# A change to a kernel

A Trainium2 kernel in raw Bass. Each change is traced through the code before it is run; then its result is given, and at the end why.

## The inputs

From the reference program:

~~~python
D_MODEL = 1024
BATCH = 1
SEQ = 256
DEPTH = 2
CTX_LEN = 256
GRID_W = 64
EPS = 1e-6
ROPE_THETA = 10000.0
Q_BLOCK = 128
M_HEADS = 4
M_DH = 96
M_WIDTH = M_HEADS * M_DH
M_CHUNK = 64
M_CONV = 3
A_HEADS = 6
A_KV = 2
A_DH = 64
A_WIDTH = A_HEADS * A_DH
L_HEADS = 4
L_NOPE = 64
L_ROPE = 32
L_QK = L_NOPE + L_ROPE
L_DV = 64
L_QRANK = 256
L_KVRANK = 128
L_WIDTH = L_HEADS * L_DV
MIX_WIDTH = M_WIDTH + A_WIDTH + L_WIDTH
IN_SIZES = (M_WIDTH, M_WIDTH, M_WIDTH, M_WIDTH, 4 * M_HEADS,
            A_WIDTH, A_KV * A_DH, A_KV * A_DH,
            L_QRANK, L_KVRANK, L_ROPE)
IN_WIDTH = sum(IN_SIZES)
D_FF = 3584
N_EXPERTS = 8
TOP_K = 2
F32 = jnp.float32
kernel_name = 'hybrid_mlstm_gqa_mla_prefix_dit'
_drawn_inputs = setup_inputs
def setup_inputs(seed: int = 0) -> dict:
    key = jax.random.key(seed)
    ks = iter(jax.random.split(key, 32))
    def nrm(shape, scale):
        return jax.random.normal(next(ks), shape, F32) * scale
    def gain(shape):
        return 1.0 + nrm(shape, 0.1)
    nd = (DEPTH + 1) // 2
    nm = DEPTH // 2
    d = D_MODEL
    gate_offset = jnp.tile(jnp.repeat(jnp.array([0.0, 3.0], F32), M_HEADS), 2)
    return {
        'x': nrm((BATCH, SEQ, d), 1.0),
        'c': nrm((BATCH, d), 1.0),
        'ctx': nrm((BATCH, CTX_LEN, d), 1.0),
        'c_ctx': nrm((d,), 1.0),
        'mod_w': nrm((DEPTH, d, 6 * d), 0.5 * d ** -0.5),
        'mod_b': nrm((DEPTH, 6 * d), 0.01),
        'norm_mix': gain((DEPTH, d)),
        'norm_ffn': gain((DEPTH, d)),
        'w_in': nrm((DEPTH, d, IN_WIDTH), d ** -0.5),
        'm_conv': nrm((DEPTH, M_CONV, 2 * M_WIDTH), M_CONV ** -0.5),
        'm_gate_b': gate_offset + nrm((DEPTH, 4 * M_HEADS), 0.5),
        'm_norm': gain((DEPTH, M_WIDTH)),
        'a_qnorm': gain((DEPTH, A_DH)),
        'a_knorm': gain((DEPTH, A_DH)),
        'l_cq_norm': gain((DEPTH, L_QRANK)),
        'l_ckv_norm': gain((DEPTH, L_KVRANK)),
        'l_wuq': nrm((DEPTH, L_QRANK, L_HEADS * L_QK), L_QRANK ** -0.5),
        'l_wukv': nrm((DEPTH, L_KVRANK, L_HEADS * (L_NOPE + L_DV)), L_KVRANK ** -0.5),
        'l_qnorm': gain((DEPTH, L_QK)),
        'l_knorm': gain((DEPTH, L_QK)),
        'w_out': nrm((DEPTH, MIX_WIDTH, d), MIX_WIDTH ** -0.5),
        'ffn_wg': nrm((nd, d, D_FF), d ** -0.5),
        'ffn_wu': nrm((nd, d, D_FF), d ** -0.5),
        'ffn_wd': nrm((nd, D_FF, d), D_FF ** -0.5),
        'moe_router': nrm((nm, d, N_EXPERTS), d ** -0.5),
        'moe_wg': nrm((nm, N_EXPERTS, d, D_FF), d ** -0.5),
        'moe_wu': nrm((nm, N_EXPERTS, d, D_FF), d ** -0.5),
        'moe_wd': nrm((nm, N_EXPERTS, D_FF, d), D_FF ** -0.5),
    }
def setup_inputs(seed=0):
    import zlib
    import numpy as np
    out = dict(_drawn_inputs(seed))
    spreads = {}
    factors = {'mod_b': 3.657,
     'm_norm': 2.774,
     'a_qnorm': 8.0,
     'a_knorm': 8.0,
     'l_cq_norm': 8.0,
     'l_ckv_norm': 6.788,
     'l_qnorm': 8.0,
     'l_knorm': 8.0}
    for name, (base, spread) in spreads.items():
        noise = np.random.default_rng([zlib.crc32(name.encode()), seed]).standard_normal(out[name].shape)
        drawn = base * np.exp(spread * noise) if base else spread * noise
        out[name] = jnp.asarray(drawn.astype(out[name].dtype))
    for name, factor in factors.items():
        out[name] = (out[name] * factor).astype(out[name].dtype)
    return out
~~~

## The kernel

This version passes the check below. Parts that the changes do not touch are left out, as marked.

~~~python
from contextlib import ExitStack
import numpy as np
import concourse.bass as bass
from concourse import mybir
F32 = mybir.dt.float32
F32R = mybir.dt.float32r
I32 = mybir.dt.int32
U32 = mybir.dt.uint32
ALU = mybir.AluOpType
ACT = mybir.ActivationFunctionType
AX = mybir.AxisListType
P = 128
NT = 4
TOK = NT * P
D = 1024
KT = D // P
EPS = 1e-6
DEPTH = 2
MH, MD = 4, 96
MW = MH * MD
AH, AKV, AD = 6, 2, 64
LH, NOPE, ROPE = 4, 64, 32
LQK = NOPE + ROPE
QRANK, KVRANK = 256, 128
FF = 3584
NE = 8
FS = 512
# ... lines 28 to 30 left out
SLOT = 4 * 512
PAIRS = 3
C_ID, C_SEL, C_MF, C_MB = 0, 128, 640, 1024
C_COSA, C_SINA, C_COSL, C_SINL = 1408, 1536, 1664, 1728
# ... lines 35 to 41 stand in the diff
    for h in range(4):
        c[h, C_SEL + h * P:C_SEL + (h + 1) * P] = 1
    t, s = np.arange(P)[:, None], np.arange(P)[None, :]
    c[:, C_MF + 128:C_MF + 256] = np.where(s <= t, 0, NEG)
# ... lines 46 to 49 left out
    rows, cols = (tok // 64).astype(np.float32), (tok % 64).astype(np.float32)
    for dim, cc, cs in ((AD, C_COSA, C_SINA), (ROPE, C_COSL, C_SINL)):
        nf = dim // 4
        inv = (np.float32(10000.0) ** (-np.arange(nf, dtype=np.float32) / np.float32(nf))).astype(np.float32)
        ar, ac = rows[:, None] * inv, cols[:, None] * inv
# ... lines 55 to 67 left out
        self.at = {}
    def add(self, name, bank):
        self.at[name] = (bank, self.count[bank])
        self.count[bank] += 1
# ... lines 72 to 74 left out
    att = [("A", h, t) for t in query_tiles(layer) for h in range(AH + LH)]
# ... lines 76 to 85 left out
def plan_banks():
    plan = BankPlan()
    for i in range(12):
        plan.add(("mod", 0, i), i % 2)
        if i:
            plan.add(("modT", 0, i - 1), 2 + (i - 1) % 2)
    plan.add(("modT", 0, 11), 3)
    pieces = modulation_pieces()
    for L in range(DEPTH):
        for k in range(KT):
            plan.add(("norm", L, "a", k), k % 4)
        for h in range(8):
            plan.add(("conv", L, h), (h + 4) % 8)
# ... lines 99 to 116 stand in the diff
                plan.add((part, L, unit), b)
            if L == 0 and unit in pieces:
                i = pieces[unit]
                if i < 12:
                    plan.add(("mod", 1, i), 3)
                if i:
                    plan.add(("modT", 1, i - 1), 4)
        gs = (0, 1) if L == 0 else (1,)
        for k in range(KT):
            plan.add(("outT", L, k), k % 4)
        for g in gs:
            for half in range(2):
                plan.add(("gateA", L, g, half), 4 + half)
# ... lines 130 to 172 left out
def build(nc, a, consts, out):
    plan = plan_banks()
# ... lines 175 to 178 left out
    with ExitStack() as ctx:
# ... lines 180 to 182 left out
        def sem(name):
            if name not in sems:
                sems[name] = ctx.enter_context(nc.semaphore(name))
            return sems[name]
# ... lines 187 to 191 left out
        def over(name, under, at, shape):
            return nc.alloc_sbuf_tensor_at(name, shape, F32R, offset=places[under] + 4 * at)
        ring = placed_sb("ring", [P, RING * SLOT])
        spare = placed_sb("spare", [P, SLOT])
        mix = placed_sb("mix", [P, 7 * SLOT])
        X = sb("X", [P, NT, D])
# ... lines 198 to 201 left out
        gains = sb("gains", [P, DEPTH, G_END])
        scr = placed_sb("scr", [P, 2048])
# ... lines 204 to 210 left out
        def view(t, at, *dims):
            n = int(np.prod(dims))
            v = t[:, at:at + n]
            if len(dims) == 1:
                return v
            if len(dims) == 2:
                return v.rearrange("p (a b) -> p a b", a=dims[0])
            return v.rearrange("p (a b c) -> p a b c", a=dims[0], b=dims[1])
        PMO = view(mix, 0, NT, 400)
        PG = view(mix, 1600, NT, 512)
        PAVCQ = view(mix, 3648, NT, 384)
        PCKV = view(mix, 5184, NT, 160)
        PMV = view(mix, 5824, NT, 384)
        QK = view(mix, 7360, 8, TOK)
        GT = view(mix, 11456, 4, TOK)
# ... lines 226 to 232 left out
        CT = view(hT, 1024, 3, TOK)
        PA = view(hT, 1024, 2, 512)
# ... lines 235 to 237 left out
        WT = view(hT, 3584, 512)
        PTM = view(mix, 1600, 512)
        XN = view(bigA, 0, NT, D)
        OROW = XN
        QR = view(bigA, 0, NT, LH, LQK)
        KR = view(bigA, 1536, NT, LH, LQK)
        rows_f = view(bigA, 3072, 2, 512)
        rows_b = view(hT, 2560, 2, 512)
        MT = view(bigB, 0, 8, TOK)
# ... lines 247 to 253 stand in the diff
        GM = view(bigA, 0, 2, P)
        SM = view(bigA, 256, 2, P)
        SMT = view(bigA, 512, 2, P)
        GBC_F = view(hT, 0, 2, D)
        SQ = view(scr, 0, NT, 512)
        SIL = view(scr, 0, 2, 512)
        H = view(scr, 1024, 512)
        SILF = view(scr, 0, NT, 512)
        MODROW = view(scr, 0, 2, 512)
        MODB = view(scr, 1024, 2, 512)
# ... lines 264 to 270 stand in the diff
        XTH, XTL = TH[:, 2:4, :].rearrange("p a (b c) -> p (a b) c", c=P), TL[:, 2:4, :].rearrange("p a (b c) -> p (a b) c", c=P)
        at_small = [0]
        def tiny(n):
# ... lines 274 to 277 left out
        cqG = tiny(6).rearrange("p (l k) -> p l k", l=2)
        ss, rs = tiny(8), tiny(4)
        gss = tiny(48)
        grs = tiny(48)
        nmax, rsum, rinv = tiny(1), tiny(4), tiny(1)
        den = tiny(2)
        dabs = tiny(2)
        stab = tiny(64).rearrange("p (k t h) -> p k t h", k=4, t=4)
        LG = tiny(16).rearrange("p (t e) -> p t e", t=2)
        RT = tiny(64).rearrange("p (k e) -> p k e", k=8)
        MX, IDXF = tiny(8), tiny(4)
# ... lines 289 to 292 left out
        OH = view(scr, 0, 2, 8)
        bank = [ctx.enter_context(nc.psum_tensor(f"bank{b}", [P, 512], F32)) for b in range(8)]
# ... lines 295 to 299 left out
        def take_out(eng, name):
            b, n = plan.at[name]
            eng.wait_ge(bank_full[b], n + 1)
            return bank[b], bank_free[b]
        def evacuated(eng, name):
            b, n = plan.at[name]
            eng.wait_ge(bank_free[b], n + 1)
# ... lines 307 to 321 left out
        def load(src, nk, n, last, pair=None):
# ... lines 323 to 337 left out
        for L in range(DEPTH):
# ... lines 339 to 384 left out
        def moe_src(e, tile):
# ... lines 386 to 388 left out
            if m == "d":
                src = w[bass.ds(e * FF + FS * j, FS), 512 * c:512 * (c + 1)]
            else:
                src = w[bass.ds(e * D + 512 * c, 512), FS * j:FS * (j + 1)]
# ... lines 393 to 405 left out
        def round_tile(act, hi, raw):
            act.activation(hi, raw, ACT.Copy).then_inc(split_hi, 1)
# ... lines 408 to 456 left out
        def modulated(eng, to, o, L, w, k, g0):
            shift, scale = (0, 1) if w == "a" else (3, 4)
            for g in range(g0, 2):
                cols = slice(256 * g, 256 * (g + 1))
                sc, sh = modT[:, L, scale, k, g:g + 1], modT[:, L, shift, k, g:g + 1]
                if eng is nc.scalar:
                    ins = eng.activation(to[:, cols], o[:, cols], ACT.Identity, scale=sc, bias=sh)
                else:
                    ins = eng.tensor_scalar(to[:, cols], o[:, cols], sc, sh, ALU.mult, ALU.add)
# ... lines 466 to 469 left out
        def _(sp):
            def fill(n):
                slot, src, nk, w = loads[n]
                if n >= RING:
                    is_free(sp, freed[n - RING])
                sp.dma_start(slot_ap(slot, nk, w), src).then_inc(slot_full[slot], 16)
# ... lines 476 to 478 left out
            with sp.Fori(1, NJ) as j:
                for i in range(6):
                    slot = (ffn_from + i) % RING
                    sp.wait_ge(split_lo, (j - 1) * 6 + (starts["ffn"] + i + 1))
                    if i < 4:
                        src = (wg, wu)[i // 2][512 * (i % 2):512 * (i % 2 + 1), bass.ds(j * FS, FS)]
                    else:
                        src = wd[bass.ds(j * FS, FS), 512 * (i % 2):512 * (i % 2 + 1)]
                    sp.dma_start(slot_ap(slot, 4, 512), src.rearrange("(k p) n -> p k n", p=P)).then_inc(slot_full[slot], 16)
# ... lines 488 to 507 left out
            over = overflow(sp)
            with sp.If(over > 0):
                experts(1)
            for t in range(2):
                sp.wait_ge(sem("out_row_ready"), t + 1)
                sp.dma_start(out[0, t * P:(t + 1) * P, :], X[:, 2 + t, :]).then_inc(sem("stored"), 16)
            sp.wait_ge(sem("stored"), 32)
        @block.gpsimd
        def _(pool):
            with nc.allow_non_contiguous_dma("small parameters"):
# ... lines 518 to 524 left out
                for L in range(DEPTH):
                    pool.dma_start(cqG[:, L, 0:2], a["l_cq_norm"][L].rearrange("(k p) -> p k", p=P)).then_inc(sem("params_loaded"), 16)
                    pool.dma_start(cqG[:, L, 2:3], a["l_ckv_norm"][L].rearrange("(k p) -> p k", p=P)).then_inc(sem("params_loaded"), 16)
                    for at, name, n in ((G_M, "m_norm", MW), (G_AQ, "a_qnorm", AD), (G_AK, "a_knorm", AD),
                                        (G_LQ, "l_qnorm", LQK), (G_LK, "l_knorm", LQK), (G_GB, "m_gate_b", 16)):
                        pool.dma_start(gains[:, L, at:at + n], a[name][L].partition_broadcast(P)).then_inc(sem("params_loaded"), 16)
# ... lines 531 to 546 left out
        def _(pe):
# ... lines 548 to 567 left out
            def product(name):
                b, n = plan.at[name]
                if n:
                    pe.wait_ge(bank_free[b], n)
                return bank[b], bank_full[b]
# ... lines 573 to 600 left out
            def project(L):
# ... lines 602 to 615 left out
                for s, (_, n) in enumerate(ROWS_OF_W):
                    rows_product([("proj", L, s, t) for t in range(NT)], range(NT), n)
            def rows_product(names, ts, n):
                banks = [product(name) for name in names]
                for half in range(2):
                    w = split_tile()
                    for t, (o, full) in zip(ts, banks):
                        for k in range(4):
                            mm = three(o[:, 0:n], features(4 * half + k, slice(t * P, (t + 1) * P)),
                                       (w[0][:, k, :], w[1][:, k, :]), half + k == 0, half + k == 4)
                        if half:
                            mm.then_inc(full, 1)
# ... lines 628 to 633 stand in the diff
                    for t in range(NT):
                        mm = pe.transpose(o[0:4, t * P:(t + 1) * P], src[:, t, :], ident)
                    mm.then_inc(full, 1)
                pe.wait_ge(sem(f"gqa_ready{L}"), 1)
                for g in range(4):
                    o, full = product(("gqaT", L, g))
# ... lines 640 to 661 stand in the diff
                    for k in range(2):
                        mm = pe.matmul(o[:, 0:LH * LQK], CT[:, k, t * P:(t + 1) * P], wq[:, k, :], start=k == 0, stop=k == 1)
# ... lines 664 to 669 stand in the diff
                    for t in range(NT):
                        mm = pe.transpose(o[0:LQK, t * P:(t + 1) * P], (QR if g < 4 else KR)[:, t, g % 4, :], ident)
                    mm.then_inc(full, 1)
            def heads(L):
                for g in range(4):
                    evacuated(pe, ("gqaT", L, g))
                for g in range(8):
                    evacuated(pe, ("mlaH", L, g))
                pe.wait_ge(sem(f"qk_ready{L}"), 2)
                def scores(u):
                    kind, h, t = u
                    nk = 256 if t < 2 else TOK
                    rows = slice(t * P, (t + 1) * P)
                    if kind == "A":
# ... lines 684 to 692 left out
                    for i, (part, mask) in enumerate((("CF", C_MF), ("CB", C_MB))):
# ... lines 694 to 697 left out
                        pe.matmul(o[:, nk - 256:nk], ident, cst[:, m0:m0 + 256], start=False, stop=True).then_inc(full, 1)
                    o, full = product(("S", L, u))
                    pe.matmul(o[:, 0:nk], QK[0:MD, h, rows], QK[0:MD, 4 + h, 0:nk], start=True, stop=True).then_inc(full, 1)
                def turn(u, n):
                    kind, h, t = u
                    src = PA[:, n % 2, :] if kind == "A" else WT
# ... lines 704 to 816 left out
            def experts(p):
# ... lines 818 to 829 left out
                def expert(e):
                    at = [0]
# ... lines 832 to 918 left out
            over = overflow(pe)
# ... lines 920 to 922 left out
        def _(act):
            step = sem("act_step")
            steps = [0]
            def then(ins):
                steps[0] += 1
                ins.then_inc(step, 1)
                act.wait_ge(step, steps[0])
            def sqrt_of(L, name, v):
                act.wait_ge(sem(f"{name}_mean{L}"), 1)
                act.activation(v, v, ACT.Sqrt).then_inc(sem(f"{name}_root{L}"), 1)
            def norm(L, w):
# ... lines 934 to 938 left out
                for t in range(2 * g0, NT):
                    act.activation(bigB[:, t * D:(t + 1) * D], X[:, t, :], ACT.Square, accum_out=ss[:, t:t + 1]).then_inc(sem(f"squares_{L}{w}"), 1)
# ... lines 941 to 948 left out
                if (L, w) == (1, "f"):
                    for k in range(0, KT, 2):
                        o, free = take_out(act, ("norm", L, w, k))
                        modulated(act, HT[:, k, :], o, L, w, k, g0).then_inc(free, 1)
                    return
                for k in range(KT):
                    if k > 1:
                        act.wait_ge(sem(f"features_{L}{w}"), k - 1)
                    o, free = take_out(act, ("norm", L, w, k))
                    modulated(act, TMPK[:, k % 2, :], o, L, w, k, g0).then_inc(free, 1)
# ... lines 959 to 961 left out
            act.dma_start(cvec[:, :, 0], a["c_ctx"].rearrange("(k p) -> p k", p=P), allow_slow_non_contiguous=True).then_inc(sem("cvec_loaded"), 16)
            act.dma_start(X[:, 0:2, :], a["ctx"][0].rearrange("(t p) d -> p t d", p=P)).then_inc(sem("x_loaded"), 16)
            act.dma_start(X[:, 2:4, :], a["x"][0].rearrange("(t p) d -> p t d", p=P)).then_inc(sem("x_loaded"), 16)
# ... lines 965 to 970 stand in the diff
                        o, _ = take_out(act, ("conv", L, h))
                        act.activation(QK[0:MD, h, :], o[0:MD, :], ACT.Identity, scale=convw[:, L, h, 1:2]).then_inc(sem(f"middle_tap{L}"), 1)
                    static_split("ScalarE", starts["in", L] + 2 * c + 3)
                for s, w in enumerate(ROWS_OF_W):
                    more = s + 1 < len(ROWS_OF_W)
                    if more:
                        static_split("ScalarE", starts["in", L] + 2 * s + 6)
                    for t in (0, 2):
                        o, free = take_out(act, ("proj", L, s, t))
                        if w == W_GQA:
                            to, src = paired(t, o)
                            act.activation(to, src, ACT.Copy)
                            act.activation(PG[:, t, 384:512], o[:, 384:512], ACT.Copy).then_inc(free, 1)
                        else:
# ... lines 985 to 1020 stand in the diff
                act.activation(SQ[:, :, 0:384].rearrange("p t (h d) -> p t h d", h=LH), QR[:, :, :, :], ACT.Square).then_inc(sem(f"mla_squares{L}"), 1)
                act.wait_ge(sem(f"mla_squares_read{L}"), 1)
                act.activation(SQ[:, :, 0:256].rearrange("p t (h d) -> p t h d", h=LH), KR[:, :, :, 0:64], ACT.Square).then_inc(sem(f"mla_squares{L}"), 1)
                sqrt_of(L, "mla", grs[:, 0:48])
                for g in range(0, 8, 2):
                    o, free = take_out(act, ("mlaH", L, g))
                    act.activation(MT[0:LQK, g, :], o[0:LQK, :], ACT.Copy).then_inc(free, 1)
            def heads(L):
                count = {"A": 0, "M": 0}
                before = {"A": None, "M": None}
                def turned(u):
# ... lines 1032 to 1034 left out
                    act.activation((PT if kind == "A" else PTM)[:, 0:nk], o[:, 0:nk], ACT.Copy).then_inc(free, 1)
                for u in mixer_units(L):
# ... lines 1037 to 1047 left out
                    else:
                        if n:
                            act.wait_ge(sem(f"weights_ready{L}"), n)
                        for i, (part, e) in enumerate((("CF", EF), ("CB", EB))):
                            o, free = take_out(act, (part, L, u))
                            act.activation(e[:, 0:nk], o[:, 0:nk], ACT.Exp, bias=stab[:, i, t, h:h + 1]).then_inc(free, 1)
# ... lines 1054 to 1058 left out
            def out_project(L):
# ... lines 1060 to 1063 left out
                act.activation(SQ[:, t0:NT, 0:MW], OROW[:, t0:NT, 0:MW], ACT.Square).then_inc(sem(f"mlstm_squares{L}"), 1)
# ... lines 1065 to 1069 left out
                for k in range(KT):
                    o, _ = take_out(act, ("outT", L, k))
                    act.activation(HH[:, k, t0 * P:], o[:, t0 * P:], ACT.Copy).then_inc(sem(f"mix_rounded{L}"), 1)
# ... lines 1073 to 1076 left out
            def spread(L, kind, to):
                for g in groups(L):
                    for half in range(2):
                        o, free = take_out(act, (kind, L, g, half))
                        act.activation(to[:, g, 512 * half:512 * (half + 1)], o[:, :], ACT.Copy).then_inc(free, 1)
            def ffn():
                def step(j, more):
                    for i in range(6):
# ... lines 1085 to 1089 left out
                        if i == 3:
                            for f in range(4):
                                b, n = ffn_at("U", j, f)
                                act.wait_ge(bank_free[b], n + 1)
                                act.activation(TH[:, f, :], SILF[:, f, :], ACT.Copy).then_inc(sem("hidden_rounded"), 1)
# ... lines 1095 to 1101 left out
            def experts(p):
                def gathered(half, b, n):
                    act.wait_ge(bank_full[b], n + 1)
                    for k in range(4):
                        f = 4 * half + k
                        ins = act.activation(XTF[:, f, :], bank[b][:, k * P:(k + 1) * P], ACT.Identity,
                                             scale=modT[:, 1, 4, f, 1:2], bias=modT[:, 1, 3, f, 1:2])
                    ins.then_inc(bank_free[b], 1)
                def expert(e, more):
                    def turned(j):
                        b, n = moe_at(p, e, "HT", j)
                        act.wait_ge(bank_full[b], n + 1)
                        act.activation(TH[:, 0, :], bank[b][:, :], ACT.Copy).then_inc(sem("expert_rounded"), 1)
                    for i, (m, j, c) in enumerate(tiles):
# ... lines 1116 to 1131 left out
                        if (m, j) == ("d", NJ - 1):
                            b, n = moe_at(p, e, "Y", c)
                            act.wait_ge(bank_full[b], n + 1)
                            act.activation(YROW[:, 512 * c:512 * (c + 1)], bank[b][:, :], ACT.Copy).then_inc(bank_free[b], 1)
# ... lines 1136 to 1163 left out
            over = overflow(act)
# ... lines 1165 to 1168 left out
        def _(dve):
            step = sem("dve_step")
            steps = [0]
            def then(ins):
                steps[0] += 1
                ins.then_inc(step, 1)
                dve.wait_ge(step, steps[0])
            def mean(L, name, dst, src, n):
                then(dve.tensor_scalar(dst, src, 1.0 / n, EPS, ALU.mult, ALU.add)) if name is None else \
                    dve.tensor_scalar(dst, src, 1.0 / n, EPS, ALU.mult, ALU.add).then_inc(sem(f"{name}_mean{L}"), 1)
            def rstd(L, name, v):
                dve.wait_ge(sem(f"{name}_root{L}"), 1)
                then(dve.reciprocal(v, v))
            dve.wait_ge(sem("consts_loaded"), 16)
            then(dve.memset(rt[:, :, :, :], 0.0))
            def modulation(L, i):
# ... lines 1185 to 1191 left out
                if i:
                    s, half = (i - 1) // 2, (i - 1) % 2
                    o, free = take_out(dve, ("modT", L, i - 1))
                    src = o[:, 0:8].rearrange("p (k g) -> p k g", g=2)
                    dst = modT[:, L, s, 4 * half:4 * half + 4, :]
                    if s in (1, 4):
                        g = normG[:, L, s // 4, 4 * half:4 * half + 4].unsqueeze(2).broadcast_to([P, 4, 2])
                        ins = dve.scalar_tensor_tensor(out=dst, in0=src, scalar=1.0, in1=g, op0=ALU.add, op1=ALU.mult)
                    else:
                        ins = dve.tensor_copy(dst, src)
                    ins.then_inc(free, 1)
            def norm(L, w):
# ... lines 1204 to 1207 left out
                for t in range(2 * g0, NT):
                    dve.tensor_scalar(XN[:, t, :], X[:, t, :], rs[:, t:t + 1], None, ALU.mult).then_inc(sem(f"normed_{L}{w}"), 1)
# ... lines 1210 to 1212 left out
                elif L == 0:
                    for i in range(PAIRS):
                        static_split(rest, first + i)
                if (L, w) == (1, "f"):
                    for k in range(1, KT, 2):
                        o, free = take_out(dve, ("norm", L, w, k))
                        modulated(dve, HT[:, k, :], o, L, w, k, g0).then_inc(free, 1)
                    return
                for k in range(KT):
                    evacuated(dve, ("norm", L, w, k))
                    then(dve.tensor_copy(HH[:, k, :], TMPK[:, k % 2, :]))
                    dve.tensor_tensor(HL[:, k, :], TMPK[:, k % 2, :], HH[:, k, :].bitcast(F32), ALU.subtract)\
                        .then_inc(sem(f"features_{L}{w}"), 1)
# ... lines 1226 to 1231 stand in the diff
                    for h in range(4 * c, 4 * c + 4):
                        dve.wait_ge(sem(f"middle_tap{L}"), h + 1)
                        o, free = take_out(dve, ("conv", L, h))
                        src, dst = o[0:MD, :].rearrange(two, s=2), QK[0:MD, h, :].rearrange(two, s=2)
                        then(dve.scalar_tensor_tensor(out=dst[:, :, 1:256], in0=src[:, :, 0:255], scalar=convw[:, L, h, 0:1],
                                                      in1=dst[:, :, 1:256], op0=ALU.mult, op1=ALU.add))
                        dve.scalar_tensor_tensor(out=dst[:, :, 0:255], in0=src[:, :, 1:256], scalar=convw[:, L, h, 2:3],
                                                 in1=dst[:, :, 0:255], op0=ALU.mult, op1=ALU.add).then_inc(free, 1)
                    static_split(rest, starts["in", L] + 2 * c + 3)
                for s, w in enumerate(ROWS_OF_W):
                    more = s + 1 < len(ROWS_OF_W)
                    if more:
                        static_split(rest, starts["in", L] + 2 * s + 6)
                    for t in (1, 3):
                        o, free = take_out(dve, ("proj", L, s, t))
                        if w == W_GQA:
                            dve.tensor_copy(*paired(t, o))
                            dve.tensor_copy(PG[:, t, 384:512], o[:, 384:512]).then_inc(free, 1)
                        else:
# ... lines 1251 to 1256 stand in the diff
                    for q in range(2):
                        sin = cst[:, sin_at + i * dim:sin_at + (i + 1) * dim].rearrange("p (a b c) -> p a b c", a=2, b=2)[:, :, q, :]
                        xo = x.rearrange("p h (a b c) -> p h a b c", a=2, b=2)[:, :, :, 1 - q, :]
                        to = tm.rearrange("p h (a b c) -> p h a b c", a=2, b=2)[:, :, :, q, :]
                        for half in range(2):
                            ins = dve.tensor_tensor(to[:, :, half, :], xo[:, :, half, :],
                                                    sin[:, half, :].unsqueeze(1).broadcast_to([P, heads_n, dim // 4]), ALU.mult)
                    then(ins)
# ... lines 1265 to 1273 stand in the diff
                g = gtmp[:, :, :].rearrange("p t (d h) -> p t d h", d=2)
                for d in range(2):
                    ins = dve.scalar_tensor_tensor(out=g[:, :, d, :], in0=f[:, :, d, :], scalar=-1.0, in1=f[:, :, d, :],
                                                   op0=ALU.mult, op1=ALU.min)
                ins.then_inc(sem(f"gate_negated{L}"), 1)
                dve.wait_ge(sem(f"gate_log{L}"), 1)
                lf = LF[:, :, :].rearrange("p t (d h) -> p t d h", d=2)
                for d in range(2):
# ... lines 1282 to 1296 stand in the diff
                        ins = dve.tensor_tensor(heads_v[:, t, h0:h1, :], heads_v[:, t, h0:h1, :],
                                                gains[:, L, at:at + AD].unsqueeze(1).broadcast_to([P, h1 - h0, AD]), ALU.mult)
                then(ins)
                rope(lambda t: PG[:, t, :].rearrange("p (h d) -> p h d", d=AD), AD, C_COSA, C_SINA, 8,
# ... lines 1301 to 1308 stand in the diff
                    parts = ((0, 512),) if d == 0 else ((0, 256), (256, 512))
                    def seg(x, lo, hi):
                        return x[:, lo:hi] if d == 0 else x[:, lo:hi][:, ::-1]
                    for n, (lo, hi) in enumerate(parts):
                        init = 0.0 if n == 0 else rows[0:4, 0, 0:1]
                        then(dve.tensor_tensor_scan(seg(rows[0:4, 0, :], lo, hi), ones.broadcast_to([4, hi - lo]),
                                                    seg(fo[0:4, :], lo, hi), init, ALU.mult, ALU.add))
                    dve.tensor_copy(rinv[0:4, 0:1], fo[0:4, 0:1]).then_inc(f_free, 1)
                    dve.tensor_tensor(crow[0:4, d, :], io[0:4, :], rows[0:4, 0, :], ALU.subtract).then_inc(i_free, 1)
                    evacuated(dve, ("gateT", L, ki))
                    for n, (lo, hi) in enumerate(parts):
                        init = 0.0 if n == 0 else rows[0:4, 1, 0:1]
# ... lines 1321 to 1348 stand in the diff
                    dve.tensor_copy(KR[:, t, :, 64:96], PCKV[:, t, 128:160].unsqueeze(1).broadcast_to([P, LH, ROPE]))
                    dve.tensor_copy(KR[:, t, :, 0:64], kv[:, :, 0:64])
                    dve.tensor_copy(VM[:, t, :, :], kv[:, :, 64:128]).then_inc(free, 1)
                dve.wait_ge(sem(f"mla_squares{L}"), 1)
                sq = SQ[:, :, 0:384].rearrange("p t (h d) -> p t h d", h=LH)
                th = "p (t h) -> p t h"
                dve.tensor_reduce(gss[:, 0:16].rearrange(th, t=NT), sq[:, :, :, 0:64], AX.X, ALU.add)
                dve.tensor_reduce(gss[:, 16:32].rearrange(th, t=NT), sq[:, :, :, 64:96], AX.X, ALU.add)\
                    .then_inc(sem(f"mla_squares_read{L}"), 1)
                dve.wait_ge(sem(f"mla_squares{L}"), 2)
                sk = SQ[:, :, 0:256].rearrange("p t (h d) -> p t h d", h=LH)
                then(dve.tensor_reduce(gss[:, 32:48].rearrange(th, t=NT), sk, AX.X, ALU.add))
                dve.tensor_scalar(grs[:, 0:16], gss[:, 0:16], 1.0 / NOPE, EPS, ALU.mult, ALU.add)
# ... lines 1362 to 1366 left out
                for x, n, at in ((QR[:, :, :, 0:64], 64, 0), (QR[:, :, :, 64:96], 32, 16), (KR[:, :, :, 0:64], 64, 32)):
                    r = grs[:, at:at + 16].rearrange(th, t=NT)
                    for t in range(NT):
                        ins = dve.tensor_tensor(x[:, t], x[:, t], r[:, t, :].unsqueeze(2).broadcast_to([P, LH, n]), ALU.mult)
                then(ins)
                for t in range(NT):
                    dve.tensor_tensor(QR[:, t], QR[:, t], gains[:, L, G_LQ:G_LQ + LQK].unsqueeze(1).broadcast_to([P, LH, LQK]), ALU.mult)
                    ins = dve.tensor_tensor(KR[:, t, :, 0:64], KR[:, t, :, 0:64],
# ... lines 1375 to 1378 left out
                dve.tensor_copy(den[:, 0:1], grs[:, 0:1]).then_inc(sem(f"mla_ready{L}"), 1)
                for g in range(1, 8, 2):
                    o, free = take_out(dve, ("mlaH", L, g))
                    dve.tensor_copy(MT[0:LQK, g, :], o[0:LQK, :]).then_inc(free, 1)
            def heads(L):
# ... lines 1384 to 1395 left out
                for u in mixer_units(L):
# ... lines 1397 to 1399 left out
                    if kind == "A":
                        o, _ = take_out(dve, ("S", L, u))
                        dve.tensor_reduce(nmax[:, 0:1], o[:, 0:nk], AX.X, ALU.max, negate=True).then_inc(sem(f"row_max{L}"), 1)
# ... lines 1403 to 1427 left out
            def out_project(L):
# ... lines 1429 to 1436 left out
                for t in range(nt):
                    v = OROW[:, t0 + t, 0:MW].rearrange("p (h d) -> p h d", h=MH)
                    ins = dve.tensor_tensor(v, v, grs[:, 4 * t:4 * t + 4].unsqueeze(2).broadcast_to([P, MH, MD]), ALU.mult)
# ... lines 1440 to 1454 left out
                for c in range(2):
# ... lines 1456 to 1458 left out
                    for t in query_tiles(L):
# ... lines 1460 to 1462 left out
                        ins = dve.tensor_tensor(X[:, t, cols], X[:, t, cols], TMPX[:, t % 2, :], ALU.add)
                        if t % 2:
                            then(ins) if (c, t) != (1, NT - 1) else None
                ins.then_inc(sem(f"x_updated_{L}f"), 1)
            def ffn():
# ... lines 1468 to 1500 left out
                for t in range(NT):
                    then(dve.tensor_tensor(YACC[:, t, :], YACC[:, t, :], GBC_F[:, t // 2, :], ALU.mult))
                    ins = dve.tensor_tensor(X[:, t, :], X[:, t, :], YACC[:, t, :], ALU.add)
                ins.then_inc(sem("x_updated_1a"), 1)
            def route():
# ... lines 1506 to 1520 left out
                for t in range(2):
                    for c in range(2):
                        ins = dve.tensor_scalar(OH[:, c, :], iota, IDXF[:, 2 * t + c:2 * t + c + 1], None, ALU.is_equal)
# ... lines 1524 to 1536 left out
            def experts(p):
                def one_hot(dst, e, weight):
                    for t in range(2):
                        ins = dve.tensor_scalar(dst[:, t, :], cst[:, C_IOTA + p * P:C_IOTA + (p + 1) * P],
# ... lines 1541 to 1601 left out
            def finish():
                for half in range(2):
                    evacuated(dve, ("gateF", 1, 1, half))
                for t in range(2):
                    then(dve.tensor_tensor(ACC[:, t, :], ACC[:, t, :], GBC_F[:, 1, :], ALU.mult))
                    dve.tensor_tensor(X[:, 2 + t, :], X[:, 2 + t, :], ACC[:, t, :], ALU.add).then_inc(sem("out_row_ready"), 1)
# ... lines 1608 to 1625 left out
            over = overflow(dve)
# ... lines 1627 to 1649 left out
~~~

## The check

Each version is built for the chip and then run in the instruction-level simulator with its race detector on. The run must end, and the outputs must be finite and agree with the reference within bounds. A version can fail by a data race, a semaphore race, a deadlock, NaN or inf, wrong values, a read of memory that it has not written, or a refusal by the build. The simulator fills memory that was never written with NaN and refuses most reads of bytes that still belong to an earlier tile.

## Change 1, to the kernel above

~~~diff
--- before.py
+++ after.py
@@ -35,7 +35,7 @@
 C_TRI, C_ONE, C_IOTA, C_END = 1792, 1920, 2048, 2304
 G_M, G_AQ, G_AK, G_LQ, G_LK, G_GB, G_END = 0, 384, 448, 512, 608, 704, 720
 W_Q, W_K, W_OG, W_GQA, W_AVCQ, W_CKV, W_MV = (0, 384), (384, 384), (1152, 400), (1552, 512), (2064, 384), (2448, 160), (768, 384)
-ROWS_OF_W = (W_OG, W_GQA, W_AVCQ, W_CKV, W_MV)
+ROWS_OF_W = (W_AVCQ, W_CKV, W_OG, W_GQA, W_MV)
 def constants():
     c = np.zeros((P, C_END), np.float32)
     c[:, C_ID:C_ID + P] = np.eye(P)
@@ -99,18 +99,18 @@
         for s in range(len(ROWS_OF_W)):
             for t in range(NT):
                 plan.add(("proj", L, s, t), 4 * ((s + 1) % 2) + t)
+        for g in range(3):
+            plan.add(("mlaT", L, g), g)
         for g in range(4):
             plan.add(("gateT", L, g), 4 + g)
         for g in range(4):
             plan.add(("gqaT", L, g), g)
-        plan.add(("stab", L), 7)
-        for g in range(3):
-            plan.add(("mlaT", L, g), 4 + g)
         for t in range(NT):
             plan.add(("mlaq", L, t), 2 * (t % 2))
             plan.add(("mlakv", L, t), 2 * (t % 2) + 1)
+        plan.add(("stab", L), 7)
         for g in range(8):
-            plan.add(("mlaH", L, g), g)
+            plan.add(("mlaH", L, g), (g + 4) % 8)
         for unit in mixer_units(L):
             for part, b in ((("S", 0), ("T", 1), ("O", 2)) if unit[0] == "A" else
                             (("CF", 3), ("CB", 4), ("S", 5), ("T", 6), ("O", 7))):
@@ -247,7 +247,7 @@
         YACC = view(bigA, 0, NT, D)
         GBC_A = view(mix, 0, 2, D)
         TMPX = view(mix, 2048, 2, 512)
-        TMPK = view(mix, 12288, 2, 512)
+        TMPK = view(scr, 0, 2, 512)
         ACC = view(bigB, 0, 2, D)
         XTF = view(bigB, 2048, KT, P)
         YROW = view(bigB, 3072, D)
@@ -264,7 +264,7 @@
         ident = cst[:, C_ID:C_ID + P]
         HH, HL = over("HH", "hT", 0, [P, KT, TOK]), over("HL", "bigB", 0, [P, KT, TOK])
         TH, TL = over("TH", "mix", 12288, [P, NT, 512]), over("TL", "spare", 0, [P, NT, 512])
-        pairs = {"A": (over("WAH", "spare", 0, [P, SLOT]), over("WAL", "scr", 0, [P, SLOT])),
+        pairs = {"A": (over("WAH", "spare", 0, [P, SLOT]), over("WAL", "mix", 11456, [P, SLOT])),
                  "B": (over("WBH", "bigA", 0, [P, SLOT]), over("WBL", "bigA", SLOT, [P, SLOT]))}
         for i in range(PAIRS):
             pairs[i] = (over(f"W{i}H", "mix", 2 * SLOT * i, [P, SLOT]), over(f"W{i}L", "mix", 2 * SLOT * i + SLOT, [P, SLOT]))
@@ -628,6 +628,13 @@
                     if not half:
                         mm.then_inc(tile_used, 1)
             def prepare(L):
+                pe.wait_ge(sem(f"latent_ready{L}"), 1)
+                for g in range(3):
+                    o, full = product(("mlaT", L, g))
+                    for t in range(NT):
+                        src = PAVCQ[:, t, 128 + g * P:128 + (g + 1) * P] if g < 2 else PCKV[:, t, 0:P]
+                        mm = pe.transpose(o[:, t * P:(t + 1) * P], src, ident)
+                    mm.then_inc(full, 1)
                 pe.wait_ge(sem(f"gates_ready{L}"), 1)
                 for g, src in enumerate((GA[:, :, 0:4], LF[:, :, 0:4], GA[:, :, 8:12], LF[:, :, 4:8])):
                     o, full = product(("gateT", L, g))
@@ -640,22 +647,6 @@
                     for t in range(NT):
                         mm = pe.transpose(o[:, t * P:(t + 1) * P], PG[:, t, g * P:(g + 1) * P], ident)
                     mm.then_inc(full, 1)
-                pe.wait_ge(sem(f"stabilisers{L}"), 2)
-                o, full = product(("stab", L))
-                for k, (rows, r) in enumerate(((rows_f, 1), (rows_b, 1), (rows_f, 0), (rows_b, 0))):
-                    for t in range(NT):
-                        mm = pe.transpose(o[:, 16 * k + 4 * t:16 * k + 4 * t + 4], rows[0:4, r, t * P:(t + 1) * P],
-                                          ident[0:4, 0:4])
-                mm.then_inc(full, 1)
-                pe.wait_ge(sem(f"latent_ready{L}"), 1)
-                for g in range(3):
-                    o, full = product(("mlaT", L, g))
-                    for t in range(NT):
-                        src = PAVCQ[:, t, 128 + g * P:128 + (g + 1) * P] if g < 2 else PCKV[:, t, 0:P]
-                        mm = pe.transpose(o[:, t * P:(t + 1) * P], src, ident)
-                    mm.then_inc(full, 1)
-                for g in range(3):
-                    evacuated(pe, ("mlaT", L, g))
                 wq, wkv = tile(), tile()
                 for t in range(NT):
                     o, full = product(("mlaq", L, t))
@@ -664,6 +655,13 @@
                     mm.then_inc(full, 1)
                     o, full = product(("mlakv", L, t))
                     pe.matmul(o[:, :], CT[:, 2, t * P:(t + 1) * P], wkv[:, 0, :], start=True, stop=True).then_inc(full, 1)
+                pe.wait_ge(sem(f"stabilisers{L}"), 2)
+                o, full = product(("stab", L))
+                for k, (rows, r) in enumerate(((rows_f, 1), (rows_b, 1), (rows_f, 0), (rows_b, 0))):
+                    for t in range(NT):
+                        mm = pe.transpose(o[:, 16 * k + 4 * t:16 * k + 4 * t + 4], rows[0:4, r, t * P:(t + 1) * P],
+                                          ident[0:4, 0:4])
+                mm.then_inc(full, 1)
                 pe.wait_ge(sem(f"mla_ready{L}"), 1)
                 for g in range(8):
                     o, full = product(("mlaH", L, g))
@@ -965,6 +963,7 @@
             act.wait_ge(sem("cvec_loaded"), 32)
             act.activation(cvec[:, :, :], cvec[:, :, :], ACT.Silu).then_inc(sem("cvec_ready"), 1)
             def project(L):
+                work = {W_CKV: square_latents, W_OG: log_sigmoid, W_GQA: square_gqa}
                 for c in range(2):
                     static_split("ScalarE", starts["in", L] + 2 * c + 2)
                     for h in range(4 * c, 4 * c + 4):
@@ -985,36 +984,47 @@
                             act.activation(PROJ[w][:, t, :], o[:, 0:w[1]], ACT.Copy).then_inc(free, 1)
                     if more:
                         static_split("ScalarE", starts["in", L] + 2 * s + 7)
-            def prepare(L):
+                    if s == 0:
+                        silu_of_convolutions(L)
+                    elif w in work:
+                        work[w](L)
+            def silu_of_convolutions(L):
+                for h in (4 + 2, 4 + 3):
+                    evacuated(act, ("conv", L, h))
                 for c in range(2):
-                    evacuated(act, ("conv", L, 4 + 3))
-                    evacuated(act, ("conv", L, 4 + 2))
                     act.activation(QK[0:MD, 4 * c:4 * c + 4, :], QK[0:MD, 4 * c:4 * c + 4, :], ACT.Silu).then_inc(sem(f"qk_ready{L}"), 1)
+            def square_latents(L):
+                for t in range(NT):
+                    for w in (W_AVCQ, W_CKV):
+                        evacuated(act, ("proj", L, ROWS_OF_W.index(w), t))
+                act.activation(SQ[:, :, 0:256], PAVCQ[:, :, 128:384], ACT.Square)
+                act.activation(SQ[:, :, 256:416], PCKV[:, :, :], ACT.Square).then_inc(sem(f"latent_squares{L}"), 1)
+                sqrt_of(L, "latent", grs[:, 0:12])
+            def log_sigmoid(L):
                 act.wait_ge(sem(f"gate_negated{L}"), 1)
                 then(act.activation(gtmp[:, :, :], gtmp[:, :, :], ACT.Exp))
                 act.activation(gtmp[:, :, :], gtmp[:, :, :], ACT.Ln, bias=1.0).then_inc(sem(f"gate_log{L}"), 1)
-                for t in (1, 3):
-                    evacuated(act, ("proj", L, 1, t))
+            def square_gqa(L):
+                for t in range(NT):
+                    evacuated(act, ("proj", L, ROWS_OF_W.index(W_GQA), t))
+                act.wait_ge(sem(f"latent_rotated{L}"), 1)
                 act.activation(SQ[:, :, :], PG[:, :, :], ACT.Square).then_inc(sem(f"gqa_squares{L}"), 1)
-                sqrt_of(L, "gqa", grs[:, 0:32])
-                for t in (1, 3):
-                    evacuated(act, ("proj", L, 2, t))
-                    evacuated(act, ("proj", L, 3, t))
-                act.wait_ge(sem(f"gqa_ready{L}"), 1)
-                act.activation(SQ[:, :, 0:256], PAVCQ[:, :, 128:384], ACT.Square)
-                act.activation(SQ[:, :, 256:416], PCKV[:, :, :], ACT.Square).then_inc(sem(f"latent_squares{L}"), 1)
-                sqrt_of(L, "latent", grs[:, 0:12])
+                sqrt_of(L, "gqa", grs[:, 16:48])
+            def prepare(L):
+                for g in range(3):
+                    o, free = take_out(act, ("mlaT", L, g))
+                    act.activation(CT[:, g, :], o[:, :], ACT.Identity, scale=cqG[:, L, g:g + 1]).then_inc(free, 1)
+                for g in range(4):
+                    o, free = take_out(act, ("gqaT", L, g))
+                    act.activation(GT[:, g, :], o[:, :], ACT.Copy).then_inc(free, 1)
+                for t in range(NT):
+                    o, free = take_out(act, ("mlaq", L, t))
+                    act.activation(QR[:, t, :, :], o[:, 0:LH * LQK].rearrange("p (h d) -> p h d", h=LH), ACT.Copy).then_inc(free, 1)
                 o, free = take_out(act, ("stab", L))
                 act.activation(stab[:, :, :, :], o[:, 0:64].rearrange("p (k t h) -> p k t h", k=4, t=4), ACT.Copy, scale=-1.0)\
                     .then_inc(free, 1)
                 evacuated(act, ("stab", L))
                 act.activation(stab[:, 2:4, :, :], stab[:, 2:4, :, :], ACT.Exp).then_inc(sem(f"stab_exp{L}"), 1)
-                for g in range(3):
-                    o, free = take_out(act, ("mlaT", L, g))
-                    act.activation(CT[:, g, :], o[:, :], ACT.Identity, scale=cqG[:, L, g:g + 1]).then_inc(free, 1)
-                for t in range(NT):
-                    o, free = take_out(act, ("mlaq", L, t))
-                    act.activation(QR[:, t, :, :], o[:, 0:LH * LQK].rearrange("p (h d) -> p h d", h=LH), ACT.Copy).then_inc(free, 1)
                 for t in range(NT):
                     evacuated(act, ("mlaq", L, t))
                     evacuated(act, ("mlakv", L, t))
@@ -1226,6 +1236,7 @@
                 if w == "a":
                     static_split(rest, first + 1)
             def project(L):
+                work = {W_CKV: norm_latents, W_OG: gates, W_GQA: norm_gqa}
                 two = "p (s t) -> p s t"
                 for c in range(2):
                     static_split(rest, starts["in", L] + 2 * c + 2)
@@ -1251,6 +1262,8 @@
                             dve.tensor_copy(PROJ[w][:, t, :], o[:, 0:w[1]]).then_inc(free, 1)
                     if more:
                         static_split(rest, starts["in", L] + 2 * s + 7)
+                    if w in work:
+                        work[w](L)
             def rope(xs, dim, cos_at, sin_at, heads_n, tmp):
                 for i in range(2):
                     x, tm = xs(2 + i), tmp(i)
@@ -1265,9 +1278,9 @@
                     cos = cst[:, cos_at + i * dim:cos_at + (i + 1) * dim].unsqueeze(1).broadcast_to([P, heads_n, dim])
                     then(dve.tensor_tensor(x, x, cos, ALU.mult))
                     then(dve.tensor_tensor(x, x, tm, ALU.add))
-            def prepare(L):
+            def gates(L):
                 for t in range(NT):
-                    evacuated(dve, ("proj", L, 0, t))
+                    evacuated(dve, ("proj", L, ROWS_OF_W.index(W_OG), t))
                 bias = gains[:, L, G_GB:G_GB + 16].unsqueeze(1).broadcast_to([P, NT, 16])
                 then(dve.tensor_tensor(GA[:, :, :], PMO[:, :, 384:400], bias, ALU.add))
                 f = GA[:, :, :].rearrange("p t (d x h) -> p t d x h", d=2, x=2)[:, :, :, 1, :]
@@ -1282,15 +1295,16 @@
                     ins = dve.scalar_tensor_tensor(out=lf[:, :, d, :], in0=f[:, :, d, :], scalar=0.0, in1=g[:, :, d, :],
                                                    op0=ALU.min, op1=ALU.subtract)
                 ins.then_inc(sem(f"gates_ready{L}"), 1)
+            def norm_gqa(L):
                 dve.wait_ge(sem(f"gqa_squares{L}"), 1)
                 then(dve.tensor_reduce(gss[:, 0:32].rearrange("p (t h) -> p t h", t=NT),
                                        SQ[:, :, :].rearrange("p t (h d) -> p t h d", d=AD), AX.X, ALU.add))
-                mean(L, "gqa", grs[:, 0:32], gss[:, 0:32], AD)
-                rstd(L, "gqa", grs[:, 0:32])
+                mean(L, "gqa", grs[:, 16:48], gss[:, 0:32], AD)
+                rstd(L, "gqa", grs[:, 16:48])
                 for t in range(NT):
-                    evacuated(dve, ("proj", L, 1, t))
+                    evacuated(dve, ("proj", L, ROWS_OF_W.index(W_GQA), t))
                 heads_v = PG[:, :, :].rearrange("p t (h d) -> p t h d", d=AD)
-                then(dve.tensor_tensor(heads_v, heads_v, grs[:, 0:32].rearrange("p (t h) -> p t h", t=NT).unsqueeze(3)
+                then(dve.tensor_tensor(heads_v, heads_v, grs[:, 16:48].rearrange("p (t h) -> p t h", t=NT).unsqueeze(3)
                                        .broadcast_to([P, NT, 8, AD]), ALU.mult))
                 for h0, h1, at in ((0, AH, G_AQ), (AH, 8, G_AK)):
                     for t in range(NT):
@@ -1301,8 +1315,30 @@
                      lambda i: SQ[:, i, :].rearrange("p (h d) -> p h d", d=AD))
                 then(dve.tensor_copy(den[:, 0:1], grs[:, 0:1]))
                 dve.tensor_copy(den[:, 1:2], grs[:, 0:1]).then_inc(sem(f"gqa_ready{L}"), 1)
+            def norm_latents(L):
+                dve.wait_ge(sem(f"latent_squares{L}"), 1)
+                dve.tensor_reduce(gss[:, 0:4], SQ[:, :, 0:256], AX.X, ALU.add)
+                dve.tensor_reduce(gss[:, 4:8], SQ[:, :, 256:384], AX.X, ALU.add)
+                then(dve.tensor_reduce(gss[:, 8:12], SQ[:, :, 384:416], AX.X, ALU.add))
+                dve.tensor_scalar(grs[:, 0:4], gss[:, 0:4], 1.0 / QRANK, EPS, ALU.mult, ALU.add)
+                dve.tensor_scalar(grs[:, 4:8], gss[:, 4:8], 1.0 / KVRANK, EPS, ALU.mult, ALU.add)
+                mean(L, "latent", grs[:, 8:12], gss[:, 8:12], ROPE)
+                rstd(L, "latent", grs[:, 0:12])
+                for t in range(NT):
+                    evacuated(dve, ("proj", L, ROWS_OF_W.index(W_AVCQ), t))
+                    evacuated(dve, ("proj", L, ROWS_OF_W.index(W_CKV), t))
+                for x, n, at in ((PAVCQ[:, :, 128:384], 256, 0), (PCKV[:, :, 0:128], 128, 4), (PCKV[:, :, 128:160], 32, 8)):
+                    ins = dve.tensor_tensor(x, x, grs[:, at:at + 4].unsqueeze(2).broadcast_to([P, NT, n]), ALU.mult)
+                ins.then_inc(sem(f"latent_ready{L}"), 1)
+                dve.wait_ge(sem(f"latent_ready{L}"), 1)
+                kr = PCKV[:, :, 128:160]
+                then(dve.tensor_tensor(kr, kr, gains[:, L, G_LK + 64:G_LK + 96].unsqueeze(1).broadcast_to([P, NT, ROPE]), ALU.mult))
+                rope(lambda t: PCKV[:, t, 128:160].unsqueeze(1), ROPE, C_COSL, C_SINL, 1,
+                     lambda i: SQ[:, i, 0:32].unsqueeze(1))
+                then(dve.tensor_copy(den[:, 0:1], grs[:, 0:1]))
+                dve.tensor_copy(den[:, 1:2], grs[:, 0:1]).then_inc(sem(f"latent_rotated{L}"), 1)
+            def prepare(L):
                 ones = cst[0:4, C_ONE:C_ONE + 1]
-                parts_f = [(slice(0, 512), None)]
                 for d, (rows, ki, kf) in enumerate(((rows_f, 0, 1), (rows_b, 2, 3))):
                     fo, f_free = take_out(dve, ("gateT", L, kf))
                     io, i_free = take_out(dve, ("gateT", L, ki))
@@ -1321,28 +1357,6 @@
                         c = seg(crow[0:4, d, :], lo, hi)
                         then(dve.tensor_tensor_scan(seg(rows[0:4, 1, :], lo, hi), c, c, init, ALU.max, ALU.max))
                     dve.tensor_tensor(rows[0:4, 0, :], rows[0:4, 0, :], rows[0:4, 1, :], ALU.add).then_inc(sem(f"stabilisers{L}"), 1)
-                for g in range(4):
-                    o, free = take_out(dve, ("gqaT", L, g))
-                    dve.tensor_copy(GT[:, g, :], o[:, :]).then_inc(free, 1)
-                dve.wait_ge(sem(f"latent_squares{L}"), 1)
-                dve.tensor_reduce(gss[:, 0:4], SQ[:, :, 0:256], AX.X, ALU.add)
-                dve.tensor_reduce(gss[:, 4:8], SQ[:, :, 256:384], AX.X, ALU.add)
-                then(dve.tensor_reduce(gss[:, 8:12], SQ[:, :, 384:416], AX.X, ALU.add))
-                dve.tensor_scalar(grs[:, 0:4], gss[:, 0:4], 1.0 / QRANK, EPS, ALU.mult, ALU.add)
-                dve.tensor_scalar(grs[:, 4:8], gss[:, 4:8], 1.0 / KVRANK, EPS, ALU.mult, ALU.add)
-                mean(L, "latent", grs[:, 8:12], gss[:, 8:12], ROPE)
-                rstd(L, "latent", grs[:, 0:12])
-                for t in range(NT):
-                    evacuated(dve, ("proj", L, 2, t))
-                    evacuated(dve, ("proj", L, 3, t))
-                for x, n, at in ((PAVCQ[:, :, 128:384], 256, 0), (PCKV[:, :, 0:128], 128, 4), (PCKV[:, :, 128:160], 32, 8)):
-                    ins = dve.tensor_tensor(x, x, grs[:, at:at + 4].unsqueeze(2).broadcast_to([P, NT, n]), ALU.mult)
-                ins.then_inc(sem(f"latent_ready{L}"), 1)
-                dve.wait_ge(sem(f"latent_ready{L}"), 1)
-                kr = PCKV[:, :, 128:160]
-                then(dve.tensor_tensor(kr, kr, gains[:, L, G_LK + 64:G_LK + 96].unsqueeze(1).broadcast_to([P, NT, ROPE]), ALU.mult))
-                rope(lambda t: PCKV[:, t, 128:160].unsqueeze(1), ROPE, C_COSL, C_SINL, 1,
-                     lambda i: SQ[:, i, 0:32].unsqueeze(1))
                 for t in range(NT):
                     o, free = take_out(dve, ("mlakv", L, t))
                     kv = o[:, :].rearrange("p (h d) -> p h d", h=LH)
~~~

### Trace

1. Hunks in order.
 - `ROWS_OF_W` becomes AVCQ, CKV, OG, GQA, MV (s = 0 to 4).
 - The plan puts `mlaT` on banks 0-2 before `gateT`, `stab` (bank 7) after `mlaq`/`mlakv`, and `mlaH` on `(g + 4) % 8`.
 - `TMPK` goes from mix 12288 to scr 0, and `WAL` from scr 0 to mix 11456.
 - PE `prepare` runs mlaT, gateT, gqaT, mlaq/mlakv, stab, mlaH. The block `evacuated(pe, ("mlaT", L, g))` is gone.
 - ScalarE: silu, latent squares, log-sigmoid and GQA squares move into `project`. It now copies `GT`.
 - VectorE: `norm_latents`, `gates` and `norm_gqa` move into `project`. GQA uses `grs[16:48]`. `latent_rotated` is new.

2. Bank plan against PE order. Proj s uses `4 * ((s + 1) % 2) + t`: s=3 on 0-3, s=4 on 4-7. mlaT then follows proj 3 on 0-2, gateT follows proj 4 on 4-7, and gqaT takes 0-3. After those come mlaq 0,2,0,2, mlakv 1,3,1,3, stab 7 after gateT g=3, and mlaH 4,5,6,7,0,1,2,3. PE issues in that order, so each `pe.wait_ge(bank_free[b], n)` counts earlier occupants only. On bank 7, mlaH g=3 waits for stab's release; on bank 0, mlaH g=4 waits for mlaq t=2. The counts agree.

3. The removed PE wait: does mlaq read `CT` before ScalarE has written it? `CT` is written with `.then_inc(free, 1)` on banks 0, 1 and 2. PE passes `product(("gqaT", L, g))` for g = 0, 1, 2 first, on those same banks, and each waits for the prior mlaT release. All three CT pieces are therefore complete before the first mlaq matmul.

4. `WAL` at mix 11456..13504 (2048 elements). QK is `view(mix, 7360, 8, TOK)`, ending at 7360+4096 = 11456, so it only touches. GT is 11456..13504, exactly the same bytes. Could GT be written while projection weights are still read? GT is copied after `take_out(act, ("gqaT", L, g))`, whose transposes PE issues after its last projection matmul. The Trainium skill's TensorE page says matmuls start and complete in program order, so the weights are finished with. The end, 13504, is inside 14336.

5. `WAL` also overlaps `W2L` (10240..12288) and TH (12288..14336). These belong to the FFN. At L=1 the first low-part split is reached on the VectorE stream after `ins.then_inc(sem("x_updated_1a"), 1)`, whose YACC operand comes from the last down products. TL in `spare` already shares bytes with `WAH` and is read by the same down products. The body of `static_split` and the pair chosen for output weights are left out. If output weights use pair A, GT must be dead by then; the printed `out_project` follows `heads`.

6. `TMPK` at scr 0..1024. MODROW and SQ share it. In norm 0 "a", ScalarE writes TMPK after a norm bank fills from XN, which VectorE writes after its modulation evacuations; MODROW's transposes are finished. The layer-1 pieces belong to the heads, before norm 0 "f". In layer 1, SILF is consumed before x_updated_1a. From TMPK to SQ: `square_latents` waits for proj evacuations, proj needs `features`, and `features` is raised by the last TMPK reader. No collision there.

7. SQ reuse inside `project`. `norm_latents` reads SQ and uses `SQ[:, i, 0:32]` as rope temporary. Then `square_gqa` waits `act.wait_ge(sem(f"latent_rotated{L}"), 1)`, raised after rope's final add, which `then` waited for. `norm_gqa` uses SQ for its rope, and `mla_squares` writes SQ later. The old gqa_ready wait on ScalarE is gone; what orders this one? ScalarE does `evacuated(act, ("mlakv", L, t))`, and VectorE releases mlakv only in `prepare`, after rope's `then` waits in `norm_gqa`. That release closes it.

8. Statistics. Latent uses `grs[0:12]`, GQA `grs[16:48]`; 48 columns fit `tiny(48)`. `gss[0:32]` is rewritten by VectorE after `mean` and `rstd` for latents, and rstd's reciprocal waits for the ScalarE root, itself after the mean. The mla stage uses all of grs after both. The `den` copies read `grs[:, 0:1]`, written by the latent reciprocal at s=1, so the bytes are defined.

9. Work inside the projection: any cycle?
 - s=0: silu waits for conv 6 and 7, released by VectorE in its earlier conv loop.
 - s=1: ScalarE gives latent_squares and waits for latent_mean; VectorE waits for squares, gives the mean and waits for the root. The next splits (8 and 9) precede the work on both engines.
 - s=2: VectorE gives gate_negated, ScalarE gives gate_log, VectorE gives gates_ready.
 - s=3: latent_rotated was produced at s=1; then the same exchange as s=1 with gqa names.
 PE waits on none of these semaphores directly until `prepare`, and none of this work waits for a PE product later than its own s, so projection banks drain.

10. `prepare` waits. PE needs latent_ready, gates_ready and gqa_ready, all raised in project. mlakv t=2 on bank 1 needs VectorE's release of t=0; VectorE gets there after its scans, which need only gateT. ScalarE runs mlaT, gqaT, mlaq, stab; PE fills stab after mlaq, with stabilisers=2 already independent of it. No circular wait is found.

11. Buffers written early. PAVCQ, PCKV, PMO and PG are in mix 0..5824, disjoint from QK and WAL. HH in hT and HL in bigB are still read by PE; CT, rows_b, rows_f and QR are written only in `prepare`, after transposes or mlaq that follow projection. Would GA, LF or gtmp, now written during projection, sit in hT? Their definitions are left out, and no printed line puts them there.

12. Readiness and indices. `evacuated(dve, ("proj", L, ROWS_OF_W.index(W_OG), t))` resolves to 2, GQA to 3, AVCQ 0, CKV 1, matching the new tuple. PE transposes PCKV columns 0:128 while rope alters 128:160, after latent_ready ordered the scaling. KR copies the rotated columns later on the same VectorE stream, after `then` waits. ScalarE reading PSUM into mix is legal; the PSUM page lists ScalarE reads.

13. Weighing. No printed line gives a fault. The riskiest new access is GT over WAL, closed by the gqaT transposes following all projection matmuls on PE; next is the dropped mlaT wait, closed by gqaT reusing banks 0-2. The unseen split helper, the load order and the placement of GA keep some doubt. The forecast is that the version should pass.

Verdict before the run: it passes the check (chance of passing: 80 in 100).

### Result

The version passed the check.

## Why change 1 passed

A near version failed with a data race:

~~~text
RaceCondition: Single-core race (core 0)
READ(mix) without proper synchronization with prior op WRITE(mix) which is Activation instruction #48, but this READ is only synchronized with Activation instructions through #47.
Prior Instruction I-7339 : ACT Activation wait:S[bank_full0]>=10 out=[dt.float32@mix_set+5184:[[14336, 128], [1, 160]]] in=[dt.float32@bank0_set:[[512, 128], [1, 160]], 0, 1, 0] func=ActivationFunctionType.Copy  update:S[bank_free0]++1
Current Instruction I-7350 : ACT Activation out=[dt.float32@scr_set+256:[[2048, 128], [512, 4], [1, 160]]] in=[dt.float32@mix_set+5184:[[14336, 128], [1, 640]], 0, 1, 0] func=ActivationFunctionType.Square  update:S[latent_squares0]++1
~~~

From that version to this one:

~~~diff
--- before.py
+++ after.py
@@ -995,5 +995,5 @@
                     act.activation(QK[0:MD, 4 * c:4 * c + 4, :], QK[0:MD, 4 * c:4 * c + 4, :], ACT.Silu).then_inc(sem(f"qk_ready{L}"), 1)
             def square_latents(L):
-                for t in (1, 3):
+                for t in range(NT):
                     for w in (W_AVCQ, W_CKV):
                         evacuated(act, ("proj", L, ROWS_OF_W.index(w), t))
@@ -1006,5 +1006,5 @@
                 act.activation(gtmp[:, :, :], gtmp[:, :, :], ACT.Ln, bias=1.0).then_inc(sem(f"gate_log{L}"), 1)
             def square_gqa(L):
-                for t in (1, 3):
+                for t in range(NT):
                     evacuated(act, ("proj", L, ROWS_OF_W.index(W_GQA), t))
                 act.wait_ge(sem(f"latent_rotated{L}"), 1)
~~~

The weakest place is ScalarE squaring rows it has just copied itself. In `project`, ScalarE copies `for t in (0, 2)` and VectorE `for t in (1, 3)`, and `square_latents` then reads every row of `PAVCQ` and `PCKV`. With `for t in (1, 3):` its waits named only VectorE's copies, and ScalarE's own copy of `PCKV` row t=0 was left uncovered.

The message shows the pair: ScalarE's copy from bank 0 to `mix_set+5184`, which is `PCKV` row t=0 (CKV is s=1, bank 0), against the Square reading 640 elements from there, synchronised only through #47. `for t in range(NT):` adds the wait on that copy's own `bank_free` increment.

The rule comes from the message: off TensorE, whose matmuls complete in program order, queue order on one engine does not make a write visible. The Trainium skill's VectorE page agrees, reporting stale same-engine reads, a ScalarE accumulator output included; this exact pair on a chip is not run.

The kernel before the change also waited on `(1, 3)`. There `act.wait_ge(sem(f"gqa_ready{L}"), 1)` stood before the latent squares and followed ScalarE's later `sqrt_of`, so earlier copies were covered; for `PG`, `then` on the Exp did so.

In the new place `latent_rotated` follows only a root issued at s=1, before the `PG` copies at s=3, so the second hunk likely closes a like race (not run alone).

The trace in hindsight. The forecast was right. Its verdict rested mainly on steps 3 and 4, the dropped mlaT wait and `GT` over `WAL`, and both hold on recount: 7360+4096 = 11456 and 11456+2048 = 13504. The gap is step 9, which says only that ScalarE "gives latent_squares" and never asks how ScalarE's own t=0 and t=2 copies are ordered before the Square; step 12 checked `evacuated` for VectorE only. Step 5 on weight pairs, step 6 on modulation timing and step 11 on `GA`, `LF` and `gtmp` leaned on left-out lines; the pass settles those doubts for the simulator only.

To carry over. When work on one engine is moved earlier, list which rows that engine itself wrote and find a wait, on that write or a later compute instruction of the engine, or an explicit drain, that covers each of those writes; a wait that only named the other engine's rows may have relied on a later handshake that no longer stands in between.
